# A change to a kernel

A Trainium2 kernel in raw Bass. Each change is traced through the code before it is run; then its result is given, and at the end why.

## The inputs

From the reference program:

~~~python
D_MODEL = 2048
BATCH = 1
SEQ = 256
DEPTH = 1
N_MEM = 256
MEM_HEADS = 4
MEM_HD = 256
BRANCH_WIDTH = 1024
MEM_WIDTH = MEM_HEADS * MEM_HD
HG_HEADS = 8
HG_DK = 128
HG_DV = 128
HG_WIDTH = HG_HEADS * HG_DK
HG_CHUNK = 64
MLA_HEADS = 8
MLA_Q_RANK = 512
MLA_KV_RANK = 512
MLA_NOPE = 128
MLA_ROPE = 64
MLA_V = 128
MLA_QK = MLA_NOPE + MLA_ROPE
MLA_WIDTH = MLA_HEADS * MLA_V
ROPE_THETA = 10000.0
Q_BLOCK = 128
N_BRANCH = 3
D_FF = -(-8 * D_MODEL // (3 * 256)) * 256
ALPHA = (2.0 * DEPTH) ** 0.25
BETA = (8.0 * DEPTH) ** -0.25
LN_EPS = 1e-5
RMS_EPS = 1e-6
IN_SPLITS = (HG_WIDTH, HG_WIDTH, HG_WIDTH, HG_WIDTH, HG_WIDTH,
             MLA_Q_RANK, MLA_KV_RANK, MLA_ROPE, MEM_WIDTH, N_BRANCH * D_MODEL)
IN_WIDTH = sum(IN_SPLITS)
kernel_name = "hybrid_hgrn2_mla_memory_deepnorm_encoder"
_drawn_inputs = setup_inputs
def setup_inputs(seed: int = 0) -> dict:
    key = jax.random.key(seed)
    ks = jax.random.split(key, 24)
    f32 = jnp.float32
    L = DEPTH
    def nrm(k, shape, scale):
        return jax.random.normal(k, shape, f32) * scale
    def gain(k, shape):
        return 1.0 + 0.02 * jax.random.normal(k, shape, f32)
    return {
        "x": nrm(ks[0], (BATCH, SEQ, D_MODEL), 1.0),
        "mem": nrm(ks[1], (BATCH, N_MEM, D_MODEL), 1.0),
        "positions": jnp.tile(jnp.arange(SEQ, dtype=jnp.int32)[None, :], (BATCH, 1)),
        "ln_emb_g": gain(ks[2], (D_MODEL,)),
        "ln_emb_b": nrm(ks[3], (D_MODEL,), 0.02),
        "hgrn_lb_logits": nrm(ks[4], (2, DEPTH + 1, HG_WIDTH), 0.5),
        "w_in": nrm(ks[5], (L, D_MODEL, IN_WIDTH), D_MODEL ** -0.5),
        "hgrn_norm_g": gain(ks[6], (L, HG_DV)),
        "mla_g_cq": gain(ks[7], (L, MLA_Q_RANK)),
        "mla_g_ckv": gain(ks[8], (L, MLA_KV_RANK)),
        "mla_w_uq": nrm(ks[9], (L, MLA_Q_RANK, MLA_HEADS * MLA_QK), MLA_Q_RANK ** -0.5),
        "mla_w_ukv": nrm(ks[10], (L, MLA_KV_RANK, MLA_HEADS * (MLA_NOPE + MLA_V)), MLA_KV_RANK ** -0.5),
        "mem_w_kv": nrm(ks[11], (L, D_MODEL, 2 * MEM_WIDTH), D_MODEL ** -0.5),
        "w_branch": nrm(ks[12], (L, N_BRANCH, BRANCH_WIDTH, D_MODEL), BETA * BRANCH_WIDTH ** -0.5),
        "w_o": nrm(ks[13], (L, D_MODEL, D_MODEL), BETA * D_MODEL ** -0.5),
        "ln1_g": gain(ks[14], (L, D_MODEL)),
        "ln1_b": nrm(ks[15], (L, D_MODEL), 0.02),
        "w_ffn_gate": nrm(ks[16], (L, D_MODEL, D_FF), D_MODEL ** -0.5),
        "w_ffn_up": nrm(ks[17], (L, D_MODEL, D_FF), D_MODEL ** -0.5),
        "w_ffn_down": nrm(ks[18], (L, D_FF, D_MODEL), BETA * D_FF ** -0.5),
        "ln2_g": gain(ks[19], (L, D_MODEL)),
        "ln2_b": nrm(ks[20], (L, D_MODEL), 0.02),
    }
def setup_inputs(seed=0):
    import zlib
    import numpy as np
    out = dict(_drawn_inputs(seed))
    spreads = {}
    factors = {'mem': 3.369,
     'ln_emb_b': 2.709,
     'hgrn_lb_logits': 8.0,
     'hgrn_norm_g': 177.424,
     'mla_g_cq': 8.0,
     'mla_g_ckv': 8.0,
     'mla_w_uq': 3.732,
     'mla_w_ukv': 3.011,
     'mem_w_kv': 3.171,
     'ln1_g': 2.673,
     'ln2_g': 24.731,
     'ln2_b': 24.382,
     'ln1_b': 6.073}
    for name, (base, spread) in spreads.items():
        noise = np.random.default_rng([zlib.crc32(name.encode()), seed]).standard_normal(out[name].shape)
        drawn = base * np.exp(spread * noise) if base else spread * noise
        out[name] = __import__('jax').numpy.asarray(drawn.astype(out[name].dtype))
    for name, factor in factors.items():
        out[name] = (out[name] * factor).astype(out[name].dtype)
    return out
~~~

## The kernel

This version passes the check below. Parts that the changes do not touch are left out, as marked.

~~~python
from contextlib import ExitStack
import numpy as np
import concourse.bass as bass
from concourse import mybir
F32 = mybir.dt.float32
F32R = mybir.dt.float32r
I32 = mybir.dt.int32
ALU = mybir.AluOpType
ACT = mybir.ActivationFunctionType
AX_X = mybir.AxisListType.X
P = 128
D = 2048
T = 256
TT = T // P
KD = D // P
BW = 1024
NB = BW // P
RANK = 512
KR = RANK // P
HEADS = 8
NOPE, ROPE, VD = 128, 64, 128
HALF = ROPE // 2
MEM_HEADS, MEM_HD = 4, 256
DFF = 5632
KF = DFF // P
PIECE = 2048
ALPHA = 2.0 ** 0.25
LN_EPS, RMS_EPS = 1e-5, 1e-6
# ... lines 29 to 31 left out
LEVELS = 8
# ... lines 33 to 40 stand in the diff
for _name, _count in PHASES:
    FIRST[_name] = PIECES
# ... lines 43 to 46 left out
GROUP = {}
_g = 0
for _name, _count in PHASES:
# ... lines 50 to 60 stand in the diff
        self.c, self.i, self.step = c, i, step
    def __add__(self, k):
        return Nth(self.c + k, self.i, self.step)
    def at(self, m):
        assert self.step % m == 0
        return self.c % m
    def over(self, m):
        assert self.step % m == 0
        return self.c // m if self.i is None else self.i * (self.step // m) + self.c // m
    def value(self):
        return self.over(1)
def hg_count(pair, step):
    return 11 * pair + (step if step < 10 else 10)
def encoder_program(nc, stream, mem_t, x, pos, ln_rows, lb_logits, hg_gain, c_gains, inv_freq, identity, level_masks,
# ... lines 75 to 78 left out
    base = -(-nc.sbuf_base // 128) * 128
# ... lines 80 to 87 stand in the diff
    ident = at("ident", 96, [P])
# ... lines 89 to 94 left out
    f_fw = at("f_fw", 104, [HEADS, T])
    f_bw = at("f_bw", 112, [HEADS, T])
    q_hg = at("q_hg", 120, [HEADS, T])
# ... lines 98 to 111 left out
    g_hg = at("g_hg", 128, [HEADS, T])
    q_mem = at("q_mem", 120, [NB, T])
# ... lines 114 to 118 left out
    c_raw = at("c_raw", 180, [2 * KR, T])
    k_rope = at("k_rope", 180, [4, 2, T])
# ... lines 121 to 124 left out
    ym_lo = at("ym_lo", 204, [NB, T], F32R)
# ... lines 126 to 132 stand in the diff
    mem_raw = at("mem_raw", 164, [KD, T])
    mem_hi = at("mem_hi", 180, [KD, T], F32R)
    mem_lo = at("mem_lo", 196, [KD, T], F32R)
    h_tok = at("h_tok", 104, [TT, D])
    ln0_rows = at("ln0_rows", 120, [2, D])
    gate = at("gate", 176, [2, 3, 512])
# ... lines 139 to 146 left out
    def cols(a, b):
        return small[:, a:b]
# ... lines 149 to 152 left out
    hgain = cols(80, 81)
    invf = cols(81, 82)
    cgain = cols(84, 84 + 2 * KR)
    head_rows = cols(92, 96)
    mv = small[:, 96:100].rearrange("p (t k) -> p t k", t=2)
# ... lines 158 to 163 stand in the diff
        side = [ctx.enter_context(nc.psum_tensor(f"side{i}", [P, 512], F32)) for i in range(4)]
        def sem(name):
            return ctx.enter_context(nc.semaphore(name))
        raw_full = [sem(f"raw_full{i}") for i in range(4)]
        h_ready = sem("h_ready")
        l_ready = sem("l_ready")
        piece_used = sem("piece_used")
        pair_free = [sem(f"pair_free{i}") for i in range(2)]
        act_step = sem("act_step")
# ... lines 173 to 179 stand in the diff
        ones_set = sem("ones_set")
        mem_h = sem("mem_h")
        mem_l = sem("mem_l")
# ... lines 183 to 195 left out
        c_squared = sem("c_squared")
        c_summed = sem("c_summed")
        c_var = sem("c_var")
        c_root = sem("c_root")
        c_scaled = sem("c_scaled")
        c_hi_done = sem("c_hi_done")
        c_lo_done = sem("c_lo_done")
        q_rotated = sem("q_rotated")
        k_rotated = sem("k_rotated")
        kz_done = sem("kz_done")
# ... lines 206 to 212 left out
        hg_gated = sem("hg_gated")
# ... lines 214 to 219 stand in the diff
        exped = sem("exped")
# ... lines 221 to 226 left out
        gate_full = [sem(f"gate_full{i}") for i in range(2)]
        merged_sum = sem("merged_sum")
        merged_h = sem("merged_h")
        merged_l = sem("merged_l")
# ... lines 231 to 234 left out
        ff_l = sem("ff_l")
# ... lines 236 to 241 left out
        def wait_taken(eng, g):
            g = g if isinstance(g, Nth) else Nth(g)
            eng.wait_ge(pair_free[g.at(2)], (Nth(g.over(2)) if g.i is None else Nth(g.c // 2, g.i, g.step // 2)).value() + 1)
        def hg_at(n, later):
            k = n - later - HG_SLOT
            return divmod(k, HG_STEPS) if 0 <= k < HG_STEPS * PAIRS else None
        @block.sync
# ... lines 249 to 255 stand in the diff
                rounds = (b - a) // 4
                if rounds > 1:
                    with sp.Fori(0, rounds) as i:
                        for j in range(4):
                            load(Nth(a + j, i, 4))
# ... lines 261 to 271 stand in the diff
                sp.dma_start(ln0_rows[:, r, :], ln_rows[r:r + 1, :].to_broadcast([P, D])).then_inc(rows_in, 16)
            load(Nth(2))
            sp.dma_start(ident[:], identity).then_inc(const_in, 16)
            sp.dma_start(masks[:], level_masks).then_inc(const_in, 16)
            sp.dma_start(small[:, 0:32], lb_logits).then_inc(const_in, 16)
# ... lines 277 to 284 left out
            for t in range(TT):
                sp.dma_start(h_scratch[t * P:(t + 1) * P, :], h_tok[:, t, :]).then_inc(h_saved, 16)
            loads(20, HG_END + 1)
            sp.wait_ge(hg_mult, hg_count(PAIRS - 1, 9) + 1)
            for w in range(4):
# ... lines 290 to 296 stand in the diff
            sp.dma_start(k_mem[:].rearrange("p (u b) t -> p u (b t)", b=2),
                         scratch[U_KM:U_KM + 4].rearrange("u p c -> p u c")).then_inc(mem_back, 16)
# ... lines 299 to 310 stand in the diff
                                    sp.wait_ge(spilled[w], 16 * (UNITS // 4))
                            wait_taken(sp, Nth(GROUP["branch"] + 3 * (cg - 2) + 2, i, 12))
                            sp.dma_start(gate[:, cg % 2, :, :],
                                         scratch[bass.ds(i * 12 + (U_GATES + 3 * cg), 3)]
                                         .rearrange("u p c -> p u c")).then_inc(gate_full[cg % 2], 16)
            first = FIRST["w_o"]
# ... lines 317 to 327 left out
            for t in range(TT):
                sp.wait_ge(out_rows, t + 1)
                sp.dma_start(out[t * P:(t + 1) * P, :], z[:, t, :]).then_inc(out_done, 16)
            sp.wait_ge(out_done, 16 * TT)
        @block.gpsimd
        def _(pool):
            pool.memset(ones[:], 1.0).then_inc(ones_set, 1)
# ... lines 335 to 341 stand in the diff
                if s == 11:
                    pool.wait_ge(hg_taken, hg_count(p, 9) + 1)
                    o = q_hg[:, 2 * p:2 * p + 2, :]
                    pool.tensor_tensor(dst, o, o, ALU.mult).then_inc(hg_packed_k, 1)
# ... lines 346 to 353 left out
                for hand, src in ((0, pre_c), (1, pre_d)):
                    last = pool.tensor_copy(
# ... lines 356 to 373 stand in the diff
        @block.scalar
        def _(act):
            steps = [0]
            def chain(ins):
                steps[0] += 1
                ins.then_inc(act_step, 1)
# ... lines 380 to 391 stand in the diff
                    if w >= 4:
                        act.wait_ge(spilled[w % 4], 16 * (w // 4))
                    if token_major:
                        src = pair[g % 2][:, j, :]
                        dst = spill[:, w % 4, :]
# ... lines 397 to 403 stand in the diff
                    else:
                        chain(ins)
                    act.dma_start(scratch[w], spill[:, w % 4, :]).then_inc(spilled[w % 4], 16)
# ... lines 407 to 422 stand in the diff
                if n == 3:
# ... lines 424 to 429 left out
                if LN_SLOT < n <= LN_SLOT + 8:
                    b = n - 1 - LN_SLOT
                    act.wait_ge(turned, b + 1)
# ... lines 433 to 446 stand in the diff
                    if 2 <= j <= 8 and j % 2 == 0:
                        if name == "f_fw" and j == 2:
# ... lines 449 to 452 left out
                if j in (4, 8):
                    c = j // 4 - 1
                    take(n, GROUP["i_hg"] + c, v_hg[:, :, c * 512:(c + 1) * 512], ACT.Copy, 512)
                j = n - FIRST["c_q"]
# ... lines 457 to 466 stand in the diff
                for name, dst in (("uq_nope", q_nope), ("uk", k_nope)):
                    j = n - FIRST[name]
                    if 1 <= j <= 2:
                        for b in range(2):
# ... lines 471 to 477 stand in the diff
                if 1 <= j <= 2:
                    take(n, GROUP["uv"] + j - 1, v_mla[:, :, (j - 1) * 512:j * 512], ACT.Copy, 512)
# ... lines 480 to 490 stand in the diff
                    k = hg_count(p, s)
# ... lines 492 to 503 left out
                now = hg_at(n, 3)
# ... lines 505 to 511 stand in the diff
            def attention(n):
# ... lines 513 to 531 left out
                if u is not None:
# ... lines 533 to 535 left out
                    else:
                        b = 2 * (u - HEADS)
                        act.activation(yc_hi[:, b:b + 2, :], side[3][:].rearrange("p (k t) -> p k t", k=2), ACT.Copy)\
                           .then_inc(y_h, 1)
# ... lines 540 to 551 stand in the diff
                                           merged[:, cg % 2, :].rearrange("p (b t) -> p b t", b=2), ACT.Copy)\
                               .then_inc(merged_h, 1)
# ... lines 554 to 560 stand in the diff
            norm_root(2)
            for b in range(8):
                act.wait_ge(turned, 8 + b + 1)
                t, k = b // 4, 4 * (b % 4)
# ... lines 565 to 573 stand in the diff
                        wait_taken(act, Nth(g - 1, i, 2))
                        act.activation(silu[:].rearrange("p (b t) -> p b t", b=2), pair[g % 2][:, :, 0:T], ACT.Silu)\
                           .then_inc(pair_free[g % 2], 1)
                    if j == 3:
                        wait_taken(act, Nth(g + 1, i, 2))
# ... lines 579 to 585 stand in the diff
        def _(dve):
            steps = [0]
            def chain(ins):
                steps[0] += 1
                ins.then_inc(dve_step, 1)
# ... lines 591 to 607 stand in the diff
                chain(last)
                chain(dve.bn_aggr(mv[:, t, :], stats[:, t, :, :].rearrange("p c k -> p (c k)")))
            def want_root():
                dve.tensor_scalar(rstd, mv[:, :, 1], LN_EPS, None, ALU.add).then_inc(var_ready, 1)
# ... lines 612 to 658 left out
            def hg_make(p, s):
# ... lines 660 to 693 left out
                if s < 8:
                    at_ = 2 * T - 4 * T // (2 * w)
                    for tot, f in ((tot_fw, f_fw), (tot_bw, f_bw)):
                        pairs = totals(tot, f)
                        flat = tot[:].rearrange("p h t -> p (h t)")
# ... lines 699 to 705 stand in the diff
# ... lines 706 to 729 left out
            def attention(n):
# ... lines 731 to 746 left out
                if u is not None:
# ... lines 748 to 751 left out
                    else:
                        b = 2 * (u - HEADS)
                        dve.tensor_tensor(yc_lo[:, b:b + 2, :], side[3][:].rearrange("p (k t) -> p k t", k=2),
                                          yc_hi[:, b:b + 2, :].bitcast(F32), ALU.subtract).then_inc(y_l, 1)
            def slot(n):
                if n == 1:
                    for t in range(TT):
# ... lines 759 to 765 stand in the diff
# ... lines 766 to 772 left out
                for d, (name, f) in enumerate((("f_fw", f_fw), ("f_bw", f_bw))):
                    j = n - FIRST[name]
                    if 2 <= j <= 8 and j % 2 == 0:
                        wait_taken(dve, GROUP[name] + j // 2 - 1)
                        for h in (j - 2, j - 1):
                            last = dve.tensor_scalar(f[:, h, :], f[:, h, :], lb_rest[:, d, h:h + 1], lb[:, d, h:h + 1],
# ... lines 779 to 794 stand in the diff
                        dve.wait_ge(c_hi_done, j + 1)
                        dve.tensor_tensor(c_lo[:, s, :], c_raw[:, s, :], c_hi[:, s, :].bitcast(F32), ALU.subtract)\
                           .then_inc(c_lo_done, 1)
# ... lines 798 to 818 left out
# ... lines 819 to 846 stand in the diff
                        free = pair_free[group.at(2)]
                        if b == 0:
                            dve.tensor_tensor(acc, src, by, ALU.mult).then_inc(free, 1)
# ... lines 850 to 873 left out
            def want_root_of_sums(last):
                chain(last)
                for t in range(TT):
                    ins = dve.bn_aggr(mv[:, t, :], stats[:, t, :, :].rearrange("p c k -> p (c k)"))
                chain(ins)
# ... lines 879 to 885 stand in the diff
# ... lines 886 to 891 left out
            n = FIRST["ffn"]
# ... lines 893 to 899 stand in the diff
                        dve.tensor_tensor(ff[:].rearrange("p (b t) -> p b t", b=2), pair[(g0 + 1) % 2][:, :, 0:T],
                                          silu[:].rearrange("p (b t) -> p b t", b=2), ALU.mult).then_inc(pair_free[(g0 + 1) % 2], 1)
                        dve.wait_ge(ff_h, i + 1)
                        dst = bass.ds(i * 2, 2)
                        dve.tensor_tensor(ff_lo[:, dst, :], ff[:].rearrange("p (b t) -> p b t", b=2),
                                          ff_hi[:, dst, :].bitcast(F32), ALU.subtract).then_inc(ff_l, 1)
# ... lines 906 to 913 stand in the diff
# ... lines 914 to 918 left out
        def _(pe):
            def begin(n):
                pe.wait_ge(l_ready, n.value() + 1)
            def begin_group(g):
                g = g if isinstance(g, Nth) else Nth(g)
# ... lines 924 to 931 stand in the diff
                    pe.matmul(out, w_hi[:, k, f], hi[:, a, :], start=first and k == 0, stop=False)
                    pe.matmul(out, w_hi[:, k, f], lo[:, a, :], start=False, stop=False)
# ... lines 934 to 941 stand in the diff
# ... lines 942 to 947 left out
            def f_piece(n, g, half, hi, lo, halves=2):
                begin(n)
                if half == 0:
                    begin_group(g)
                for b in range(2):
                    mm = features(n, pair[g.at(2)][:, b, 0:T], 256, b * P, 8, 8 * half, hi, lo, half == 0,
                                  half == halves - 1)
                mm.then_inc(piece_used, 1)
# ... lines 956 to 966 left out
            def turn(b, src, k0, rows):
# ... lines 968 to 971 left out
                for j in range(4):
# ... lines 973 to 979 stand in the diff
# ... lines 980 to 1050 left out
            def after(n):
# ... lines 1052 to 1058 stand in the diff
                        for b in range(KR):
                            mm = pe.matmul(side[2][:, 0:T], ones[:], c_sq[:, b, :], start=b == 0, stop=b == KR - 1)
                        mm.then_inc(c_summed, 1)
                now = hg_at(n, 1)
                if now:
                    hg_multiply(*now)
                attention(n)
# ... lines 1066 to 1090 stand in the diff
                    n = FIRST[name] + j
# ... lines 1092 to 1099 left out
            for r in range(2):
                n = Nth(FIRST["k_rope"] + r)
                begin(n)
# ... lines 1103 to 1108 stand in the diff
            with pe.Fori(0, 2) as i:
# ... lines 1110 to 1116 stand in the diff
            pe.wait_ge(turned_l, 16)
# ... lines 1118 to 1124 stand in the diff
    w_mem, w_branch, w_o = inputs["mem_w_kv"][0], inputs["w_branch"][0], inputs["w_o"][0]
    w_gate, w_up, w_down = inputs["w_ffn_gate"][0], inputs["w_ffn_up"][0], inputs["w_ffn_down"][0]
    at, begin = 0, {}
    for name, width in (("q", BW), ("i", BW), ("f_fw", BW), ("f_bw", BW), ("g", BW), ("c_q", RANK), ("c_kv", RANK),
                        ("k_rope", ROPE), ("q_mem", BW), ("gates", 3 * D)):
        begin[name] = at
# ... lines 1131 to 1135 left out
    def features(w, c0, width):
        for c in range(c0, c0 + width, 256):
            for half in range(2):
                yield cut(w, 8 * half, 8, slice(c, c + 256))
    def tokens(w, c0, width, quarters=4):
# ... lines 1141 to 1146 left out
    rope = uq + NOPE + np.arange(HALF)
# ... lines 1148 to 1158 stand in the diff
    for part in (0, NOPE):
        for four in range(2):
# ... lines 1161 to 1166 stand in the diff
    for c in range(0, D, 256):
# ... lines 1168 to 1210 left out
~~~

## The check

Each version is built for the chip and then run in the instruction-level simulator with its race detector on. The run must end, and the outputs must be finite and agree with the reference within bounds. A version can fail by a data race, a semaphore race, a deadlock, NaN or inf, wrong values, a read of memory that it has not written, or a refusal by the build. The simulator fills memory that was never written with NaN and refuses most reads of bytes that still belong to an earlier tile.

## Change 1, to the kernel above

~~~diff
--- before.py
+++ after.py
@@ -33,8 +33,8 @@
 PI_A, PI_B = 6.28125, 0.0019350051879882812
 PI_C = 2 * np.pi - PI_A - PI_B
 ROUND = 12582912.0
-PHASES = [("mem_k", 8), ("mem_v", 8), ("q_mem", 8), ("g_hg", 8), ("f_fw", 8), ("f_bw", 8), ("q_hg", 8), ("i_hg", 8),
-          ("c_q", 4), ("c_kv", 4), ("uq_nope", 2), ("uq_rope", 1), ("uk", 2), ("uv", 2), ("k_rope", 2),
+PHASES = [("mem_k", 8), ("mem_v", 8), ("c_q", 4), ("c_kv", 4), ("f_fw", 8), ("f_bw", 8), ("q_hg", 8), ("i_hg", 8),
+          ("uq_nope", 2), ("uq_rope", 1), ("uk", 2), ("uv", 2), ("k_rope", 2), ("q_mem", 8), ("g_hg", 8),
           ("gates", 48), ("branch", 24), ("w_o", 16), ("ffn", 88), ("down", 44)]
 FIRST = {}
 PIECES = 0
@@ -50,11 +50,13 @@
     GROUP[_name] = _g
     _g += GROUPS[_name]
 U_KM, U_VM, U_QM, U_G, U_GATES = 0, 4, 8, 12, 16
+LOOK = 2
 UNITS = U_GATES + 24
 LN_SLOT = 5
-HG_SLOT, HG_STEPS, PAIRS = 57, 12, 4
+HG_SLOT, HG_STEPS, PAIRS = FIRST["i_hg"] + 1, 13, 4
 HG_END = HG_SLOT + HG_STEPS * PAIRS + 3
-ATTN_SLOTS = [84 + 3 * u for u in range(HEADS)] + [114 + 3 * u for u in range(MEM_HEADS)]
+ATTN_SLOTS = [FIRST["q_mem"] + 4 + 4 * u for u in range(HEADS)] + [HG_END + 10 + 3 * u for u in range(MEM_HEADS)]
+assert ATTN_SLOTS[-1] + 4 < FIRST["branch"]
 UNITS_ATTN = len(ATTN_SLOTS)
 class Nth:
     def __init__(self, c, i=None, step=0):
@@ -80,8 +82,8 @@
     def at(name, kb, shape, dt=F32):
         return nc.alloc_sbuf_tensor_at(name, [P] + shape, dt, offset=base + int(kb * KB))
     raw = at("raw", 0, [4, PIECE])
-    weight_hi = at("weight_hi", 32, [2, PIECE], F32R)
-    weight_lo = at("weight_lo", 48, [2, PIECE], F32R)
+    weight_lo = at("weight_lo", 0, [4, PIECE], F32R)
+    weight_hi = at("weight_hi", 32, [4, PIECE], F32R)
     act_hi = at("act_hi", 64, [KD, T], F32R)
     act_lo = at("act_lo", 80, [KD, T], F32R)
     ln2_rows = at("ln2_rows", 64, [2, D])
@@ -126,7 +128,8 @@
     yc_hi = at("yc_hi", 160, [NB, T], F32R)
     yc_lo = at("yc_lo", 168, [NB, T], F32R)
     spill = at("spill", 212, [4, 512])
-    c_sq = at("c_sq", 212, [KR, T])
+    c_sq = at("c_sq", 136, [KR, T])
+    c_rs = at("c_rs", 140, [T])
     rope_x = at("rope_x", 212, [2, 2, T])
     rope_t = at("rope_t", 216, [2, 2, T])
     prob = at("prob", 220, [2, T])
@@ -158,6 +161,7 @@
     rstd = cols(100, 102)
     row_max = cols(104, 106)
     row_sum = cols(106, 108)
+    spare = cols(108, 109)
     stats = small[:, 128:176].rearrange("p (t c k) -> p t c k", t=2, c=4)
     with ExitStack() as ctx:
         pair = [ctx.enter_context(nc.psum_tensor(f"pair{i}", [P, 2, 512], F32)) for i in range(2)]
@@ -173,7 +177,7 @@
         dve_step = sem("dve_step")
         pool_step = sem("pool_step")
         spilled = [sem(f"spilled{i}") for i in range(4)]
-        mem_in = [sem(f"mem_in{i}") for i in range(2)]
+        mem_in = [sem(f"mem_in{i}") for i in range(8)]
         x_in = [sem(f"x_in{i}") for i in range(2)]
         rows_in = sem("rows_in")
         const_in = sem("const_in")
@@ -214,6 +218,8 @@
         yh_h = sem("yh_h")
         yh_l = sem("yh_l")
         g_back = sem("g_back")
+        g_open = sem("g_open")
+        gates_open = sem("gates_open")
         mem_back = sem("mem_back")
         scored = sem("scored")
         maxed = sem("maxed")
@@ -249,7 +255,7 @@
         def _(sp):
             def load(n):
                 if n.c >= 4:
-                    sp.wait_ge(l_ready, (n + -3).value())
+                    sp.wait_ge(piece_used, (n + -3).value())
                 src = stream[n.c] if n.i is None else stream[bass.ds(n.value(), 1)].rearrange("o p c -> p (o c)")
                 sp.dma_start(raw[:, n.at(4), :], src).then_inc(raw_full[n.at(4)], 16)
             def loads(a, b):
@@ -261,11 +267,13 @@
                     a += 4 * rounds
                 for n in range(a, b):
                     load(Nth(n))
-            half = KD // 2
-            sp.dma_start(mem_raw[:, 0:half, :], mem_t[:, 0:half, :]).then_inc(mem_in[0], 16)
-            load(Nth(0))
-            sp.dma_start(mem_raw[:, half:KD, :], mem_t[:, half:KD, :]).then_inc(mem_in[1], 16)
-            load(Nth(1))
+            for c in range(8):
+                two = slice(2 * c, 2 * c + 2)
+                sp.dma_start(mem_raw[:, two, :], mem_t[:, two, :]).then_inc(mem_in[c], 16)
+                if c == 0:
+                    load(Nth(0))
+                if c == 3:
+                    load(Nth(1))
             for t in range(TT):
                 sp.dma_start(h_tok[:, t, :], x[t * P:(t + 1) * P, :]).then_inc(x_in[t], 16)
             for r in range(2):
@@ -290,7 +298,7 @@
                 sp.wait_ge(spilled[w], 16 * (U_G // 4 + 1))
             sp.dma_start(g_hg[:].rearrange("p (u b) t -> p u (b t)", b=2),
                          scratch[U_G:U_G + 4].rearrange("u p c -> p u c")).then_inc(g_back, 16)
-            loads(HG_END + 1, HG_END + 7)
+            loads(HG_END + 1, HG_END + 8)
             sp.wait_ge(yh_l, 1)
             sp.dma_start(q_mem[:].rearrange("p (u b) t -> p u (b t)", b=2),
                          scratch[U_QM:U_QM + 4].rearrange("u p c -> p u c")).then_inc(mem_back, 16)
@@ -299,12 +307,12 @@
             sp.dma_start(v_mem[:].rearrange("p j t c -> p (j t) c"),
                          scratch[U_VM:U_VM + 4].rearrange("u p c -> p u c")).then_inc(mem_back, 16)
             first = FIRST["branch"]
-            loads(HG_END + 7, first)
+            loads(HG_END + 8, first)
             with sp.Fori(0, 2) as i:
                 for cg in range(4):
                     for b in range(3):
                         load(Nth(first + 3 * cg + b, i, 12))
-                        if b == 1:
+                        if b == (2 if cg == 0 else 1):
                             if cg == 0:
                                 sp.wait_ge(valued, UNITS_ATTN)
                                 for w in range(4):
@@ -335,7 +343,7 @@
             def hg_pack_k(p, s):
                 k = hg_count(p, s)
                 dst = k_hat[:, k % 2]
-                if s == 10:
+                if s in (10, 12):
                     return
                 if k >= 2:
                     pool.wait_ge(hg_mult, k - 1)
@@ -356,18 +364,14 @@
                         dst.rearrange("p h (b e c) -> p (h b) e c", e=2, c=w)[:, :, hand, :],
                         src[:].rearrange("p h (b e c) -> p (h b) e c", e=2, c=w)[:, :, hand, :])
                 last.then_inc(hg_packed_k, 1)
+            for j in range(2):
+                for g in range(2):
+                    wait_taken(pool, GROUP["c_q"] + 2 * j + g)
+                if j:
+                    pool.wait_ge(c_summed, j)
+                c = c_raw[:, KR * j:KR * (j + 1), :]
+                pool.tensor_tensor(c_sq[:], c, c, ALU.mult).then_inc(c_squared, 1)
             for n in range(HG_SLOT, HG_END + 1):
-                if n == 68 or n == 72:
-                    j = (n - 68) // 4
-                    for g in range(2):
-                        wait_taken(pool, GROUP["c_q"] + 2 * j + g)
-                    if j == 0:
-                        for w in range(4):
-                            pool.wait_ge(spilled[w], 16 * (U_GATES // 4))
-                    else:
-                        pool.wait_ge(c_summed, j)
-                    c = c_raw[:, KR * j:KR * (j + 1), :]
-                    pool.tensor_tensor(c_sq[:], c, c, ALU.mult).then_inc(c_squared, 1)
                 now = hg_at(n, 0)
                 if now:
                     hg_pack_k(*now)
@@ -380,12 +384,10 @@
                 act.wait_ge(act_step, steps[0])
             def split_hi(n):
                 act.wait_ge(raw_full[n.at(4)], (Nth(n.c // 4, n.i, n.step // 4).value() + 1) * 16)
-                if n.c >= 2:
-                    act.wait_ge(piece_used, (n + -1).value())
-                act.activation(weight_hi[:, n.at(2), :], raw[:, n.at(4), :], ACT.Copy).then_inc(h_ready, 1)
+                act.activation(weight_hi[:, n.at(4), :], raw[:, n.at(4), :], ACT.Copy).then_inc(h_ready, 1)
             def ended(n):
                 act.wait_ge(piece_used, n.value() if isinstance(n, Nth) else n)
-            def spill_group(n, g, unit, func, token_major=False):
+            def spill_group(n, g, unit, token_major=False):
                 ended(n)
                 for j in range(2 if token_major else 1):
                     w = unit + j
@@ -397,7 +399,7 @@
                     else:
                         src = pair[g % 2][:, :, 0:T]
                         dst = spill[:, w % 4, :].rearrange("p (b t) -> p b t", b=2)
-                    ins = act.activation(dst, src, func)
+                    ins = act.activation(dst, src, ACT.Copy)
                     if j == (1 if token_major else 0):
                         ins.then_inc(pair_free[g % 2], 1)
                         wait_taken(act, g)
@@ -407,16 +409,16 @@
             def take(n, g, dst, func, columns=T):
                 ended(n)
                 act.activation(dst, pair[g % 2][:, :, 0:columns], func).then_inc(pair_free[g % 2], 1)
-            half = KD // 2
-            for c in range(2):
+            for c in range(8):
+                two = slice(2 * c, 2 * c + 2)
                 act.wait_ge(mem_in[c], 16)
-                act.activation(mem_hi[:, c * half:(c + 1) * half, :], mem_raw[:, c * half:(c + 1) * half, :], ACT.Copy)\
-                   .then_inc(mem_h, 1)
+                act.activation(mem_hi[:, two, :], mem_raw[:, two, :], ACT.Copy).then_inc(mem_h, 1)
                 if c == 0:
                     split_hi(Nth(0))
             split_hi(Nth(1))
+            split_hi(Nth(2))
             def slot(n):
-                split_hi(Nth(n + 1))
+                split_hi(Nth(n + LOOK))
                 if n == 1:
                     act.wait_ge(var_ready, 1)
                     act.activation(rstd, rstd, ACT.Sqrt).then_inc(root_ready, 1)
@@ -433,14 +435,16 @@
                     t, k = b // 4, 4 * (b % 4)
                     act.activation(act_hi[:, k:k + 4, t * P:(t + 1) * P],
                                    side[b % 4][:].rearrange("p (k t) -> p k t", k=4), ACT.Copy).then_inc(turned_h, 1)
-                for name, unit, func in (("mem_k", U_KM, ACT.Copy), ("q_mem", U_QM, ACT.Copy),
-                                         ("g_hg", U_G, ACT.Sigmoid)):
+                for name, unit, count in (("mem_k", U_KM, 8), ("q_mem", U_QM, 8), ("g_hg", U_G, 8),
+                                          ("gates", U_GATES, 48)):
                     j = n - FIRST[name]
-                    if 2 <= j <= 8 and j % 2 == 0:
-                        spill_group(n, GROUP[name] + j // 2 - 1, unit + j // 2 - 1, func)
+                    if 2 <= j <= count and j % 2 == 0:
+                        if name == "q_mem" and j == 2:
+                            act.wait_ge(kz_done, 1)
+                        spill_group(n, GROUP[name] + j // 2 - 1, unit + j // 2 - 1)
                 j = n - FIRST["mem_v"]
                 if j in (4, 8):
-                    spill_group(n, GROUP["mem_v"] + j // 4 - 1, U_VM + 2 * (j // 4 - 1), ACT.Copy, True)
+                    spill_group(n, GROUP["mem_v"] + j // 4 - 1, U_VM + 2 * (j // 4 - 1), True)
                 for name, dst, func in (("f_fw", f_fw, ACT.Sigmoid), ("f_bw", f_bw, ACT.Sigmoid),
                                         ("q_hg", q_hg, ACT.Silu)):
                     j = n - FIRST[name]
@@ -457,10 +461,10 @@
                 if 2 <= j <= 8 and j % 2 == 0:
                     take(n, GROUP["c_q"] + j // 2 - 1, c_raw[:, j - 2:j, :], ACT.Copy)
                 for j in range(2):
-                    if n == 69 + 4 * j:
+                    if n == FIRST["c_q"] + 5 + 4 * j:
                         act.wait_ge(c_var, j + 1)
-                        act.activation(rope_t[:, 1, 0, :], rope_t[:, 1, 0, :], ACT.Sqrt).then_inc(c_root, 1)
-                    if n == 70 + 4 * j:
+                        act.activation(c_rs[:], c_rs[:], ACT.Sqrt).then_inc(c_root, 1)
+                    if n == FIRST["c_q"] + 6 + 4 * j:
                         act.wait_ge(c_scaled, j + 1)
                         act.activation(c_hi[:, KR * j:KR * (j + 1), :], c_raw[:, KR * j:KR * (j + 1), :], ACT.Copy)\
                            .then_inc(c_hi_done, 1)
@@ -471,7 +475,8 @@
                             take(n, GROUP[name] + 2 * (j - 1) + b, dst[:, 4 * (j - 1) + 2 * b:4 * (j - 1) + 2 * b + 2, :],
                                  ACT.Copy)
                 if n == FIRST["uq_rope"] + 1:
-                    act.wait_ge(c_lo_done, 1)
+                    for w in range(4):
+                        act.wait_ge(spilled[w], 16 * 2)
                     for b in range(2):
                         take(n, GROUP["uq_rope"] + b, rope_x[:, b, :, :], ACT.Copy)
                 j = n - FIRST["uv"]
@@ -480,11 +485,6 @@
                 if n == FIRST["k_rope"] + 2:
                     act.wait_ge(q_rotated, 1)
                     take(n, GROUP["k_rope"], rope_x[:, 0, :, :], ACT.Copy)
-                j = n - FIRST["gates"]
-                if 2 <= j <= 48 and j % 2 == 0:
-                    if j == 2:
-                        act.wait_ge(kz_done, 1)
-                    spill_group(n, GROUP["gates"] + j // 2 - 1, U_GATES + j // 2 - 1, ACT.Sigmoid)
                 now = hg_at(n, 0)
                 if now and now[1] <= 8:
                     p, s = now
@@ -505,7 +505,10 @@
                 if now and now[1] == 11:
                     act.wait_ge(hg_taken, hg_count(*now) + 1)
                     act.activation(hg_rs[:], hg_rs[:], ACT.Sqrt).then_inc(hg_root, 1)
-                if n == HG_END + 3:
+                if n == HG_END + 2:
+                    act.wait_ge(g_back, 16)
+                    act.activation(g_hg[:], g_hg[:], ACT.Sigmoid).then_inc(g_open, 1)
+                if n == HG_END + 4:
                     act.wait_ge(hg_gated, 1)
                     act.activation(yh_hi[:], q_hg[:], ACT.Copy).then_inc(yh_h, 1)
                 attention(n)
@@ -540,12 +543,15 @@
             for n in range(1, FIRST["branch"]):
                 slot(n)
             n = FIRST["branch"]
-            split_hi(Nth(n + 1))
-            spill_group(n, GROUP["gates"] + 23, UNITS - 1, ACT.Sigmoid)
+            split_hi(Nth(n + LOOK))
+            spill_group(n, GROUP["gates"] + 23, UNITS - 1)
             with act.Fori(0, 2) as i:
                 for cg in range(4):
                     for b in range(3):
-                        split_hi(Nth(n + 2 + 3 * cg + b, i, 12))
+                        split_hi(Nth(n + 1 + LOOK + 3 * cg + b, i, 12))
+                        if b == 0:
+                            act.wait_ge(gate_full[cg % 2], (i * 2 + (cg // 2 + 1)) * 16)
+                            act.activation(gate[:, cg % 2], gate[:, cg % 2], ACT.Sigmoid).then_inc(gates_open, 1)
                         if b == 2:
                             act.wait_ge(merged_sum, i * 4 + (cg + 1))
                             act.activation(act_hi[:, bass.ds(i * 8 + 2 * cg, 2), :],
@@ -554,7 +560,7 @@
             n = FIRST["w_o"]
             with act.Fori(0, 4) as i:
                 for j in range(4):
-                    split_hi(Nth(n + 2 + j, i, 4))
+                    split_hi(Nth(n + 1 + LOOK + j, i, 4))
             def norm_root(k):
                 act.wait_ge(var_ready, k)
                 act.activation(rstd, rstd, ACT.Sqrt).then_inc(root_ready, 1)
@@ -565,9 +571,10 @@
                 act.activation(act_hi[:, k:k + 4, t * P:(t + 1) * P],
                                side[b % 4][:].rearrange("p (k t) -> p k t", k=4), ACT.Copy).then_inc(turned_h, 1)
             n = FIRST["ffn"]
+            act.activation(spare, hgain, ACT.Silu)
             with act.Fori(0, 22) as i:
                 for j in range(4):
-                    split_hi(Nth(n + 2 + j, i, 4))
+                    split_hi(Nth(n + 1 + LOOK + j, i, 4))
                     if j == 1:
                         g = GROUP["ffn"]
                         ended(Nth(n + 2, i, 4))
@@ -579,7 +586,7 @@
                         act.activation(ff_hi[:, bass.ds(i * 2, 2), :], ff[:].rearrange("p (b t) -> p b t", b=2),
                                        ACT.Copy).then_inc(ff_h, 1)
             n = FIRST["down"]
-            for m in range(n + 2, PIECES):
+            for m in range(n + 1 + LOOK, PIECES):
                 split_hi(Nth(m))
             norm_root(3)
         @block.vector
@@ -591,17 +598,17 @@
                 dve.wait_ge(dve_step, steps[0])
             def split_lo(n):
                 dve.wait_ge(h_ready, (n + 1).value())
-                dve.tensor_tensor(weight_lo[:, n.at(2), :], raw[:, n.at(4), :], weight_hi[:, n.at(2), :].bitcast(F32),
+                dve.tensor_tensor(weight_lo[:, n.at(4), :], raw[:, n.at(4), :], weight_hi[:, n.at(4), :].bitcast(F32),
                                   ALU.subtract).then_inc(l_ready, 1)
-            half = KD // 2
-            for c in range(2):
+            for c in range(8):
                 dve.wait_ge(mem_h, c + 1)
-                s = slice(c * half, (c + 1) * half)
-                dve.tensor_tensor(mem_lo[:, s, :], mem_raw[:, s, :], mem_hi[:, s, :].bitcast(F32), ALU.subtract)\
+                two = slice(2 * c, 2 * c + 2)
+                dve.tensor_tensor(mem_lo[:, two, :], mem_raw[:, two, :], mem_hi[:, two, :].bitcast(F32), ALU.subtract)\
                    .then_inc(mem_l, 1)
                 if c == 0:
                     split_lo(Nth(0))
             split_lo(Nth(1))
+            split_lo(Nth(2))
             def row_stats(t, src):
                 for c in range(4):
                     last = dve.bn_stats(stats[:, t, c, :], src[:, t, c * 512:(c + 1) * 512])
@@ -699,7 +706,7 @@
                         last = dve.tensor_tensor(flat[:, at_:at_ + 2 * n], pairs[:, :, 0], pairs[:, :, 1], ALU.mult)
                 last.then_inc(hg_made, 1)
             def hg_take(p, s):
-                if s == 10:
+                if s in (10, 12):
                     return
                 k = hg_count(p, s)
                 bank = side[k % 2]
@@ -759,7 +766,7 @@
                         dve.wait_ge(x_in[t], 16)
                         row_stats(t, h_tok)
                     want_root()
-                split_lo(Nth(n + 1))
+                split_lo(Nth(n + LOOK))
                 if n == 2:
                     dve.wait_ge(rows_in, 32)
                     norm_rows(1, h_tok, ln0_rows, h_done)
@@ -779,16 +786,16 @@
                                                      ALU.mult, ALU.add)
                         last.then_inc(f_done, 1)
                 for j in range(2):
-                    if n == 69 + 4 * j:
+                    if n == FIRST["c_q"] + 5 + 4 * j:
                         dve.wait_ge(c_summed, j + 1)
-                        dve.tensor_scalar(rope_t[:, 1, 0, :], side[2][:, 0:T], 1.0 / RANK, RMS_EPS, ALU.mult, ALU.add)\
+                        dve.tensor_scalar(c_rs[:], side[2][:, 0:T], 1.0 / RANK, RMS_EPS, ALU.mult, ALU.add)\
                            .then_inc(c_var, 1)
-                    if n == 70 + 4 * j:
+                    if n == FIRST["c_q"] + 6 + 4 * j:
                         dve.wait_ge(c_root, j + 1)
-                        chain(dve.reciprocal(rope_t[:, 1, 0, :], rope_t[:, 1, 0, :]))
+                        chain(dve.reciprocal(c_rs[:], c_rs[:]))
                         for b in range(KR * j, KR * (j + 1)):
                             last = dve.scalar_tensor_tensor(out=c_raw[:, b, :], in0=c_raw[:, b, :],
-                                                            scalar=cgain[:, b:b + 1], in1=rope_t[:, 1, 0, :],
+                                                            scalar=cgain[:, b:b + 1], in1=c_rs[:],
                                                             op0=ALU.mult, op1=ALU.mult)
                         last.then_inc(c_scaled, 1)
                         s = slice(KR * j, KR * (j + 1))
@@ -819,28 +826,28 @@
                 now = hg_at(n, 4)
                 if now and now[1] == 11:
                     hg_norm(now[0])
-                if n == HG_END + 2:
-                    dve.wait_ge(g_back, 16)
+                if n == HG_END + 3:
+                    dve.wait_ge(g_open, 1)
                     dve.wait_ge(hg_normed, 4)
                     dve.tensor_tensor(q_hg[:], q_hg[:], g_hg[:], ALU.mult).then_inc(hg_gated, 1)
-                if n == HG_END + 4:
+                if n == HG_END + 5:
                     dve.wait_ge(yh_h, 1)
                     dve.tensor_tensor(yh_lo[:], q_hg[:], yh_hi[:].bitcast(F32), ALU.subtract).then_inc(yh_l, 1)
                 attention(n)
             for n in range(1, FIRST["branch"]):
                 slot(n)
             n = FIRST["branch"]
-            split_lo(Nth(n + 1))
+            split_lo(Nth(n + LOOK))
             g0 = GROUP["branch"]
             with dve.Fori(0, 2) as i:
                 for cg in range(4):
                     acc = merged[:, cg % 2, :].rearrange("p (b t) -> p b t", b=2)
                     for b in range(3):
                         j = 3 * cg + b
-                        split_lo(Nth(n + 2 + j, i, 12))
+                        split_lo(Nth(n + 1 + LOOK + j, i, 12))
                         dve.wait_ge(piece_used, (Nth(n + 1 + j, i, 12)).value())
                         if b == 0:
-                            dve.wait_ge(gate_full[cg % 2], (i * 2 + (cg // 2 + 1)) * 16)
+                            dve.wait_ge(gates_open, i * 4 + (cg + 1))
                         src = pair[(g0 + j) % 2][:, :, 0:T]
                         by = gate[:, cg % 2, b, :].rearrange("p (b t) -> p b t", b=2)
                         group = Nth(g0 + j, i, 12)
@@ -879,7 +886,7 @@
                 want_root()
             for c in range(4):
                 for j in range(4):
-                    split_lo(Nth(n + 2 + 4 * c + j))
+                    split_lo(Nth(n + 1 + LOOK + 4 * c + j))
                 if c == 0:
                     dve.wait_ge(z_in, 16)
                 dve.wait_ge(piece_used, n + 4 * c + 4)
@@ -893,7 +900,7 @@
             g0 = GROUP["ffn"]
             with dve.Fori(0, 22) as i:
                 for j in range(4):
-                    split_lo(Nth(n + 2 + j, i, 4))
+                    split_lo(Nth(n + 1 + LOOK + j, i, 4))
                     if j == 3:
                         dve.wait_ge(piece_used, Nth(n + 4, i, 4).value())
                         wait_taken(dve, Nth(g0, i, 2))
@@ -906,8 +913,8 @@
             n = FIRST["down"]
             g0 = GROUP["down"]
             for m in range(n + 1, PIECES + 1):
-                if m + 1 < PIECES:
-                    split_lo(Nth(m + 1))
+                if m + LOOK < PIECES:
+                    split_lo(Nth(m + LOOK))
                 if (m - n) % 11 == 0:
                     c = (m - n) // 11 - 1
                     dve.wait_ge(piece_used, m)
@@ -924,8 +931,8 @@
                 if g.c >= 2:
                     wait_taken(pe, g + -2)
             def features(n, out, width, column, kts, k0, hi, lo, first, last):
-                w_hi = weight_hi[:, n.at(2), :].rearrange("p (k c) -> p k c", c=width)
-                w_lo = weight_lo[:, n.at(2), :].rearrange("p (k c) -> p k c", c=width)
+                w_hi = weight_hi[:, n.at(4), :].rearrange("p (k c) -> p k c", c=width)
+                w_lo = weight_lo[:, n.at(4), :].rearrange("p (k c) -> p k c", c=width)
                 for k in range(kts):
                     f = slice(column, column + P)
                     a = k0 + k
@@ -934,8 +941,8 @@
                     mm = pe.matmul(out, w_lo[:, k, f], hi[:, a, :], start=False, stop=last and k == kts - 1)
                 return mm
             def tokens(n, g, k0, hi, lo, first, last):
-                w_hi = weight_hi[:, n.at(2), :].rearrange("p (k c) -> p k c", c=512)
-                w_lo = weight_lo[:, n.at(2), :].rearrange("p (k c) -> p k c", c=512)
+                w_hi = weight_hi[:, n.at(4), :].rearrange("p (k c) -> p k c", c=512)
+                w_lo = weight_lo[:, n.at(4), :].rearrange("p (k c) -> p k c", c=512)
                 begin(n)
                 for t in range(TT):
                     out = pair[g % 2][:, t, :]
@@ -973,7 +980,7 @@
                     mm = pe.transpose(side[b % 4][:, j * P:(j + 1) * P], src[:, t, (k + j) * P:(k + j + 1) * P], ident[:])
                 mm.then_inc(turned, 1)
             def hg_multiply(p, s):
-                if s == 10:
+                if s in (10, 12):
                     return
                 k = hg_count(p, s)
                 bank = side[k % 2]
@@ -1052,7 +1059,7 @@
                 if LN_SLOT <= n < LN_SLOT + 8:
                     turn(n - LN_SLOT, h_tok, 0, h_done)
                 for j in range(2):
-                    if n == 68 + 4 * j:
+                    if n == FIRST["c_q"] + 4 + 4 * j:
                         pe.wait_ge(c_squared, j + 1)
                         if j:
                             pe.wait_ge(c_var, j)
@@ -1066,25 +1073,36 @@
             def f_phase(name, count, hi, lo):
                 for j in range(count):
                     n = FIRST[name] + j
+                    if name == "mem_k":
+                        pe.wait_ge(mem_l, 4 * (j % 2) + 4)
                     f_piece(Nth(n), Nth(GROUP[name] + j // 2), j % 2, hi, lo)
                     after(n)
             def t_phase(name, count, quarters, hi, lo):
                 for j in range(count):
                     n = FIRST[name] + j
+                    if name == "w_o" and j < quarters:
+                        pe.wait_ge(merged_l, 2 * j + 2)
+                    if name == "down" and j < quarters:
+                        pe.wait_ge(ff_l, 2 * j + 2)
                     t_piece(Nth(n), GROUP[name] + j // quarters, j % quarters, quarters, hi, lo)
                     after(n)
             pe.wait_ge(const_in, 16 * 8)
             pe.wait_ge(ones_set, 1)
-            pe.wait_ge(mem_l, 2)
             f_phase("mem_k", 8, mem_hi, mem_lo)
             t_phase("mem_v", 8, 4, mem_hi, mem_lo)
             pe.wait_ge(turned_l, 8)
-            with pe.Fori(0, 10) as i:
-                for j in range(4):
-                    f_piece(Nth(FIRST["q_mem"] + j, i, 4), Nth(GROUP["q_mem"] + j // 2, i, 2), j % 2, act_hi, act_lo)
-            t_phase("i_hg", 8, 4, act_hi, act_lo)
             f_phase("c_q", 4, act_hi, act_lo)
             f_phase("c_kv", 4, act_hi, act_lo)
+            f_piece(Nth(FIRST["f_fw"]), Nth(GROUP["f_fw"]), 0, act_hi, act_lo)
+            after(FIRST["f_fw"])
+            f_piece(Nth(FIRST["f_fw"] + 1), Nth(GROUP["f_fw"]), 1, act_hi, act_lo)
+            f_piece(Nth(FIRST["f_fw"] + 2), Nth(GROUP["f_fw"] + 1), 0, act_hi, act_lo)
+            f_piece(Nth(FIRST["f_fw"] + 3), Nth(GROUP["f_fw"] + 1), 1, act_hi, act_lo)
+            with pe.Fori(0, 5) as i:
+                for j in range(4):
+                    f_piece(Nth(FIRST["f_fw"] + 4 + j, i, 4), Nth(GROUP["f_fw"] + 2 + j // 2, i, 2), j % 2, act_hi,
+                            act_lo)
+            t_phase("i_hg", 8, 4, act_hi, act_lo)
             for name, c in (("uq_nope", 0), ("uq_rope", 0), ("uk", 1)):
                 pe.wait_ge(c_lo_done, c + 1)
                 for j in range(GROUPS[name] // 2):
@@ -1103,6 +1121,8 @@
                 features(n, pair[GROUP["k_rope"] % 2][:, r, 0:T], P, 0, KD, 0, act_hi, act_lo, True, True)\
                     .then_inc(piece_used, 1)
                 after(n.c)
+            f_phase("q_mem", 8, act_hi, act_lo)
+            f_phase("g_hg", 8, act_hi, act_lo)
             f_phase("gates", 48, act_hi, act_lo)
             pe.wait_ge(yh_l, 1)
             pe.wait_ge(y_l, UNITS_ATTN)
@@ -1110,7 +1130,6 @@
                 for j in range(12):
                     hi, lo = ((yh_hi, yh_lo), (ym_hi, ym_lo), (yc_hi, yc_lo))[j % 3]
                     f_piece(Nth(FIRST["branch"] + j, i, 12), Nth(GROUP["branch"] + j, i, 12), 0, hi, lo, 1)
-            pe.wait_ge(merged_l, 8)
             t_phase("w_o", 16, 4, act_hi, act_lo)
             for b in range(8):
                 turn(b, z, 8, h_done)
@@ -1118,7 +1137,6 @@
             with pe.Fori(0, 22) as i:
                 for j in range(4):
                     f_piece(Nth(FIRST["ffn"] + j, i, 4), Nth(GROUP["ffn"] + j // 2, i, 2), j % 2, act_hi, act_lo)
-            pe.wait_ge(ff_l, 22)
             t_phase("down", 44, 11, ff_hi, ff_lo)
 def _pieces(inputs):
     w_in, w_uq, w_ukv = inputs["w_in"][0], inputs["mla_w_uq"][0], inputs["mla_w_ukv"][0]
@@ -1148,11 +1166,11 @@
     ukv = heads[:, None] * (NOPE + VD)
     yield from features(w_mem, 0, BW)
     yield from tokens(w_mem, BW, BW)
-    for name in ("q_mem", "g", "f_fw", "f_bw", "q"):
+    yield from features(w_in, begin["c_q"], RANK)
+    yield from features(w_in, begin["c_kv"], RANK)
+    for name in ("f_fw", "f_bw", "q"):
         yield from features(w_in, begin[name], BW)
     yield from tokens(w_in, begin["i"], BW)
-    yield from features(w_in, begin["c_q"], RANK)
-    yield from features(w_in, begin["c_kv"], RANK)
     for four in range(2):
         yield cut(w_uq, 0, KR, nope[4 * four:4 * four + 4].ravel())
     yield cut(w_uq, 0, KR, np.concatenate([rope.ravel(), (rope + HALF).ravel()]))
@@ -1161,6 +1179,8 @@
             yield cut(w_ukv, 0, KR, (ukv + part + np.arange(P))[4 * four:4 * four + 4].ravel())
     for r in range(2):
         yield cut(w_in, 0, KD, np.tile(begin["k_rope"] + r * HALF + np.arange(HALF), 4))
+    yield from features(w_in, begin["q_mem"], BW)
+    yield from features(w_in, begin["g"], BW)
     for c in range(0, D, 256):
         for b in range(3):
             yield from features(w_in, begin["gates"] + b * D + c, 256)
~~~

### Trace

1. The diff in order.
   - PHASES is reordered: c_q and c_kv move early; q_mem and g_hg go after k_rope.
   - LOOK is 2, HG_STEPS is 13, and the slot lists change.
   - weight_lo becomes [4, PIECE] at 0 KB, over raw. weight_hi becomes [4, PIECE] at 32.
   - c_sq moves from 212 to 136. c_rs (140) and spare (column 108) are new.
   - mem_in becomes eight semaphores. g_open and gates_open are new.
   - SP: load waits on piece_used, mem comes in eight chunks, and load bounds and the cg 0 gate load move.
   - Pool: the c_sq squares leave the slot loop.
   - ACT: lookahead 2, gates and g spilled raw, Sigmoid applied after reload, a dummy Silu.
   - DVE: lookahead 2, c_rs, later g multiply, gates_open.
   - PE: at(4), split waits for mem_l, merged_l and ff_l, a new phase order. The stream follows it.

2. Phase starts: mem_k 0, mem_v 8, c_q 16, c_kv 20, f_fw 24, f_bw 32, q_hg 40, i_hg 48, uq_nope 56, uq_rope 58, uk 59, uv 61, k_rope 63, q_mem 65, g_hg 73, gates 81, branch 129, w_o 153, ffn 169, down 257, end 301. HG_SLOT is 49 and HG_END is 49+52+3 = 104. Attention slots are 69..97 by 4, then 114, 117, 120, 123. The assert holds, as 127 < 129. `_pieces` yields c_q, c_kv, f_fw, f_bw, q, i, the small weights, k_rope, q_mem, g, gates: the same order.

3. Does weight_lo over raw lose data? 4 x 2048 x 4 B = 32 KiB, so both span 0..32 and weight_hi spans 32..64, ending at act_hi. DVE reads raw slot n%4 and writes the same bytes elementwise, after h_ready n+1, which is after ACT's read. PE reads after l_ready. Load n waits for piece_used >= n-3, so piece n-4 is finished: load 4 waits for 1, load 100 for 97. ACT rewrites weight_hi slot n%4 only after raw_full, which carries that wait. The removed piece_used wait in split_hi is thereby replaced. F32R data is still written by ACT and DVE into F32R tensors.

4. Split coverage. Prologue: 0, 1, 2. Slots 1..128 give 3..130, slot 129 gives 131. The branch loop gives 132..155, w_o 156..171, ffn 172..259, down 260..300. DVE's down loop starts at m = 258 with 260 and stops at 300. None is missed or doubled on either engine. Steps 12 and 4 divide by 4 for `at(4)`.

5. Startup. mem_l reaches 4 after k tiles 0..7 and 8 after the rest; `4 * (j % 2) + 4` matches half 0 and half 1. Load 4 now depends on PE, which waits for const_in 128. The printed constant DMAs precede; the remaining ones, in lines 277 to 284, are left out.

6. The c path. Takes of c_raw are at slots 18, 20, 22, 24. c_raw (180..188) covers mem_hi, last read by piece 15, and `ended(18)` covers that. Pool squares after wait_taken. PE sums in after(20) and after(24); the latter is called explicitly with `after(FIRST["f_fw"])`. DVE at 21 and 25, ACT root at 21 and 25, scaling at 22 and 26. The second square waits for c_summed 1, the second sum for c_var 1. No cycle: DVE slot 21 needs piece 20 only, whose split was in slot 18.

7. Do c_sq (136..140) and c_rs (140..141) hit live bytes? ln0_rows ends at 136 and mem_raw starts at 164. Owners between are in left-out lines. HG buffers there would be written from slot 49 on, after both sums. Nothing printed collides.

8. PE's Fori covers pieces 28..47 and groups f_fw+2..f_fw+11, after pieces 24..27. No `after` work falls in 25..47: turns end at 12, HG starts at 50, attention at 69. f_fw over h_tok is taken at slot 26, later than the turns; its special line at j == 2 is left out.

9. Spills. Unit order stays 0..39. rope_x (212..216) lies on spill; ACT now waits spilled[w] >= 32, two units per buffer after units 0..7, which is all that has been issued. The q_mem spill at slot 67 waits for kz_done, which replaces the wait at gates. Both reuse directions are covered.

10. HG tail. SP has loaded up to 104 when it waits for hg_mult 43, given by PE in after(98). That needs splits no further than about 101. The g spills end at slot 81. ACT slot 106 waits g_back, Sigmoid, g_open; DVE 107 multiplies; ACT 108 copies; DVE 109 gives yh_l. DVE slot 109 first splits 111, and `loads(HG_END + 1, HG_END + 8)` ends with 111. That bound closes the possible deadlock. Step 12 is skipped by Pool, PE and hg_take; hg_count maps it to the number of step 11 and nothing is counted twice. The mem attention starts at 114, after the reload.

11. Could the branch entry deadlock? ACT at 129 splits 131 before its last spill, and SP waits for that spill. With `b == (2 if cg == 0 else 1)` load 131 precedes the wait, so it closes. ACT cg 0 b 0 needs load 132, right after the gate DMA, whose wait is for an old group. ACT cg 1 b 0 needs load 135, hence piece_used 132, available after DVE took group 0 with gates_open 1. ACT cg 2 b 0 needs 138, hence piece 134, which needs group 3 taken with gates_open 2, already given. In trip i = 1, 144 needs piece 140, hence group 9 taken with gates_open 4, also given.

12. Gate data: the wait `i * 2 + (cg // 2 + 1)` times 16 counts loads per half. The next DMA into that half waits for the DVE group taken, which follows the Sigmoid by gates_open. Values match the former Sigmoid before spilling.

13. w_o: merged_l 2j+2 covers four k tiles, two per cg. DVE at c = 0 splits up to 159, needing piece_used 156, which PE reaches without a DVE take of this group. At c = 3, split 171 needs 168. SP lines 317 to 327, which may hold waits between loads, are left out and undecidable.

14. ffn: ACT i = 1 j = 3 splits 179, needing piece 175; that needs group g+1, taken by DVE in trip 0. Down: ff_l 2j+2 covers four tiles at two per trip, ending at 22. `spare` at column 108 touches none of mv, rstd, row_max, row_sum or stats. hgain is ordered for ACT through piece_used, since PE waited for const_in.

15. Weighing: the riskiest access is the in-place weight_lo over raw with a reload, closed by `sp.wait_ge(piece_used, (n + -3).value())`. The two lookahead deadlocks are closed by the load bound 111 and the b == 2 case. What remains is in unseen lines: the owner of 136..141 and SP's waits in w_o. The forecast is a pass.

Verdict before the run: it passes the check (chance of passing: 77 in 100).

### Result

The version passed the check.

## Why change 1 passed

A near version failed with a data race:

~~~text
RaceCondition: Single-core race (core 0)
WRITE(rope_x_98) without proper synchronization with prior op READ(spill_95) that updates spilled0 to 32, but this WRITE only waited on spilled0 >= 16. The prior op is SDMA packets on HWDGE queue of Activation (qActDynamicHW) engines 0,1,2,3,4,5,6,7,8,9,10,11,12,13,14,15 (#4 on engine 0).
Prior Instruction I-840 : ACT DMACopy wait:S[act_step]>=1 out=[dt.float32@scratch_set+262144:[[512, 128], [1, 512]]] in=[dt.float32@spill_95_set:[[2048, 128], [1, 512]]] queue=qActDynamicHW mode=Copy oob_is_err=True cce_op=AluOpType.bypass single_packet=False ant_dge_precooked=True  update:S[spilled0]+=16
[cut]
~~~

From that version to this one:

~~~diff
--- before.py
+++ after.py
@@ -313,5 +313,5 @@
                     for b in range(3):
                         load(Nth(first + 3 * cg + b, i, 12))
-                        if b == 1:
+                        if b == (2 if cg == 0 else 1):
                             if cg == 0:
                                 sp.wait_ge(valued, UNITS_ATTN)
@@ -476,5 +476,6 @@
                                  ACT.Copy)
                 if n == FIRST["uq_rope"] + 1:
-                    act.wait_ge(c_lo_done, 1)
+                    for w in range(4):
+                        act.wait_ge(spilled[w], 16 * 2)
                     for b in range(2):
                         take(n, GROUP["uq_rope"] + b, rope_x[:, b, :, :], ACT.Copy)
@@ -571,5 +572,5 @@
                                side[b % 4][:].rearrange("p (k t) -> p k t", k=4), ACT.Copy).then_inc(turned_h, 1)
             n = FIRST["ffn"]
-            act.activation(spare, spare, ACT.Silu)
+            act.activation(spare, hgain, ACT.Silu)
             with act.Fori(0, 22) as i:
                 for j in range(4):
~~~

The weakest place is the reuse of the `spill` bytes. `rope_x` (212 to 216 KB) lies on spill slots 0 and 1, and `rope_t` (216 to 220) on 2 and 3.

In the starting kernel, Pool waited for `spilled[w]` at `16 * (U_GATES // 4)`, which is 64, before it wrote `c_sq` at 212. ACT's `c_lo_done` wait inherited that order through the square, the sum and the scaling. The change moves `c_sq` to 136 and drops the Pool wait, so `c_lo_done` no longer says anything about the spills.

The near version kept only `act.wait_ge(c_lo_done, 1)`. Its message names the pair: the `rope_x` write against I-840, the ACT-queue DMA reading `spill`, which raises `spilled0` to 32, while the writer had waited only for 16. The offset 262144 is 4 x 128 x 512, so this is unit 4. The 16 is the wait made before unit 4 reused slot 0.

Here `act.wait_ge(spilled[w], 16 * 2)` covers units 0 to 7, two per slot, which is every spill issued before slot 59. The deciding rule is the Trainium skill's DMA page: only the full completion count says that a DMA is done, and the order on the issuing engine does not.

On a chip. No chip run of this version is shown, and a pass in the simulator leaves that open.

The trace in hindsight. The forecast was right. Step 9 decided it, with the right bytes, units and threshold; it left out `rope_t` on slots 2 and 3 and did not say that the old protection came from the Pool wait.

Steps resting on left-out lines or a guess include 5 and 14 (the other constant loads), 7 (owners of 136 to 141), 8 (the special line at j == 2), 9 (what raises `kz_done`), 10 ("after the reload" needs a wait on `mem_back`, not printed; slot 114 alone proves nothing), and 13 (SP in w_o). The pass settles these doubts for the check only. The deadlock that step 11 sees closed by `b == (2 if cg == 0 else 1)`, and the near version's Silu on unwritten `spare`, are not run separately.

To carry over. When a scratch buffer moves and its wait goes with it, list every other tile on the old bytes that was ordered only through that wait, and give its first writer the full DMA completion count of all transfers issued from those bytes.
